# A change to a kernel

A Trainium2 kernel in Tile. Each change is traced through the code before it is run; then its result is given, and at the end why.

## The inputs

From the reference program:

~~~python
D_MODEL = 1024
BATCH = 1
SEQ = 1024
DEPTH = 2
N_MIXERS = 2
EPS = 1e-6
A_EXPAND = 2
A_WIDTH = A_EXPAND * D_MODEL
A_CHUNK = 128
A_HEADS = 16
A_HEAD_DIM = A_WIDTH // A_HEADS
B_GROUPS = ((128, 1), (512, 4), (2048, 16))
B_N_GROUPS = len(B_GROUPS)
B_HEADS = 16
B_HEAD_DIM = 64
B_WIDTH = B_HEADS * B_HEAD_DIM
B_QKV = B_N_GROUPS * 3 * B_WIDTH
B_TOTAL_HEADS = B_N_GROUPS * B_HEADS
REL_BUCKETS = 32
REL_EXACT = 8
REL_MAX_DISTANCE = 1024
N_A_LAYERS = (DEPTH + 1) // 2
N_B_LAYERS = DEPTH // 2
NEG_INF = -1e30
DEPTH_2 = 1
N_META = 16
CHUNK = 128
PAD = CHUNK - N_META
HEAD_DIM = 64
SB_HEADS = 4
SB_W = SB_HEADS * HEAD_DIM
SSD_HEADS = 8
SSD_W = SSD_HEADS * HEAD_DIM
SSD_GROUPS = 2
SSD_STATE = 128
SSD_CONV = 4
SSD_CONV_DIM = SSD_W + 2 * SSD_GROUPS * SSD_STATE
HG_HEADS = 4
HG_DK = 64
HG_DV = 64
HG_W = HG_HEADS * HG_DV
D_MIX = SB_W + SSD_W + HG_W
D_FF = 4 * D_MODEL
TINY = 1e-30
_first_inputs = second_inputs
_narrow_inputs = second_inputs
def setup_inputs(seed=0):
    out = dict(first_inputs(seed))
    for name, value in second_inputs(seed + 1).items():
        if name != "x":
            out[name + "_2"] = value
    return out
def setup_inputs(seed=0):
    import zlib
    import numpy as np
    out = dict(_drawn_inputs(seed))
    spreads = {}
    factors = {'ssd_D_2': 29.437}
    for name, (base, spread) in spreads.items():
        noise = np.random.default_rng([zlib.crc32(name.encode()), seed]).standard_normal(out[name].shape)
        drawn = base * np.exp(spread * noise) if base else spread * noise
        out[name] = jnp.asarray(drawn.astype(out[name].dtype))
    for name, factor in factors.items():
        out[name] = (out[name] * factor).astype(out[name].dtype)
    return out
~~~

## The kernel

This version passes the check below. Parts that the changes do not touch are left out, as marked.

~~~python
from contextlib import ExitStack
import math
import numpy as np
import concourse.bass as bass
import concourse.tile as tile
from concourse import mybir
from concourse._compat import with_exitstack
F32 = mybir.dt.float32
F32R = mybir.dt.float32r
AF = mybir.ActivationFunctionType
ALU = mybir.AluOpType
PSUM = bass.MemoryType.PSUM
D = 1024
S = 1024
KT = 8
HALF = 512
NM = 16
EPS = 1e-6
BW = (383, 511, 127)
PHASES = {
    "A": ({"!": 0, "e": 3, "d": 6, "h": 2, "a": 16, "b": 16, "g": 4, "j": 2, "f": 2}, (4, 0),
          {"yo0": "b", "x0": "b", "yo1": "a", "x1": "a", "acc": "d", "nf": "e", "sq": "h"}),
    "B": ({"!": 0, "z": 5, "b": 13, "d": 5, "g": 4, "a": 12, "c": 3, "f": 4, "k": 6}, (4, 0),
          {"A": "a", "D": "b", "B": "b", "C": "c", "E": "z", "G": "g", "H": "d", "I": "k", "J": "z", "K": "f", "L": "d",
           "yo0": "a", "x0": "aaaaffff", "yo1": "b", "x1": "bbbbbddd", "acc": "z", "nf": "z", "sq": "z", "ld": "cg"}),
    "M": ({"x": 16, "l": 6, "y": 1, "t": 1, "n": 4, "p": 2, "q": 4, "s": 12, "!": 0}, (2, 2), {
        "SQ": "s", "VT": "s", "Q": "q", "R": "l", "ER": "n", "GM": "n", "P": "p", "S1": "l", "S3": "n", "ST": "t",
        "LF": "s", "KT": "s", "VV": "s", "LFM": "l", "HS": "n", "YH": "x", "QH": "x", "YS": "y",
        "x0": "x", "x1": "x", "acc": "y", "nf": "l", "sq": "p", "ld": "q"}),
    "F": ({"x": 16, "r1": 16, "r0": 16, "t": 3, "!": 0}, (4, 0), {}),
}
class Kern:
    def __init__(self, ctx, tc, a, out, stop=None):
        self.ctx, self.tc, self.nc = ctx, tc, tc.nc
        self.a, self.out, self.stop = a, out, stop
        self.pools = None
        pool = lambda name, bufs, **kw: ctx.enter_context(tc.tile_pool(name=name, bufs=bufs, **kw))
        self.gconst = pool("gconst", 1)
        self.wp = pool("w", 1)
        self.hl = pool("hl", 16)
        self.dram = pool("dram", 1, space=bass.MemoryType.DRAM)
        nc = self.nc
        c = self.gconst.tile([128, 128], F32, name="ident")
        nc.sync.dma_start(out=c, in_=a["ident"])
        self.ident = c
        self.ones128 = self.gconst.tile([128, 128], F32, name="ones128")
        nc.vector.memset(self.ones128, 1.0)
        self.dtr = self.gconst.tile([128, 9, 8], F32, name="dtr")
        nc.vector.memset(self.dtr, 0.0)
        self.gmlp = self.gconst.tile([128, KT], F32, name="gmlp")
        nc.sync.dma_start(out=self.gmlp, in_=a["gmlp"])
        self.mhalf = self.gconst.tile([128, 1], F32, name="mhalf")
        nc.vector.memset(self.mhalf, -0.5)
        self.ones = self.ones128[:, 0:1]
        ctx.callback(lambda: self.pools.close())
    def u(self, b, shape=(128, HALF), dt=F32, name="u"):
        b = self.roles.get(b, b)
        return self.bins[b].tile(list(shape), dt, tag="bin", name=name)
    def ux(self, kind, k, name):
        b = self.roles[kind]
        return self.u(b[k % len(b)], name=name)
    def phase(self, name):
        if self.pools is not None:
            self.pools.close()
        self.pools = ExitStack()
        pool = lambda n, bufs, **kw: self.pools.enter_context(self.tc.tile_pool(name=n + name, bufs=bufs, **kw))
        bins, (psb, pzb), self.roles = PHASES[name]
        self.bins = {}
        for b, n in bins.items():
            if b == "!":
                self.const = pool("const", 1)
            else:
                self.bins[b] = pool("bin_" + b, n)
        self.small = pool("small", 2)
        self.ps = pool("ps", psb, space=PSUM)
        self.pz = pool("pz", pzb, space=PSUM) if pzb else None
        self.pa = pool("pa", 8 - psb - pzb, space=PSUM)
    def weight(self, blk, hi_bufs=3, n=1024):
        nc, wp = self.nc, self.wp
        raw = wp.tile([128, n], F32, tag="wraw", name="wraw", bufs=2)
        nc.sync.dma_start(out=raw, in_=blk)
        hi = wp.tile([128, n], F32R, tag="whi", name="whi", bufs=hi_bufs)
        lo = wp.tile([128, n], F32R, tag="wlo", name="wlo", bufs=hi_bufs)
        nc.scalar.activation(out=hi, in_=raw, func=AF.Copy)
        nc.vector.tensor_tensor(out=lo, in0=raw, in1=hi.bitcast(F32), op=ALU.subtract)
        return hi, lo
    def mm3(self, out, lh, ll, rh, rl, start, stop):
        mm = self.nc.tensor.matmul
        mm(out, lhsT=lh, rhs=rh, start=start, stop=False)
        mm(out, lhsT=lh, rhs=rl, start=False, stop=False)
        mm(out, lhsT=ll, rhs=rh, start=False, stop=stop)
    def split(self, hl, f, eng=None):
        nc = self.nc
        nc.scalar.activation(out=hl[0], in_=f, func=AF.Copy)
        (eng or nc.vector).tensor_tensor(out=hl[1], in0=f, in1=hl[0].bitcast(F32), op=ALU.subtract)
    def rsqrt(self, r, a, n):
        nc = self.nc
        p = a.shape[0]
        e = self.mhalf[0:p].to_broadcast([p, n])
        nc.gpsimd.tensor_tensor(out=r, in0=a, in1=e, op=ALU.pow)
        t = self.small.tile([128, n], F32, tag="rst%d" % n, name="rst")[0:p]
        for _ in range(2):
            nc.vector.tensor_tensor(out=t, in0=r, in1=r, op=ALU.mult)
            nc.vector.scalar_tensor_tensor(out=t, in0=t, scalar=-0.5, in1=a, op0=ALU.mult, op1=ALU.mult)
            nc.vector.scalar_tensor_tensor(out=r, in0=t, scalar=1.5, in1=r, op0=ALU.add, op1=ALU.mult)
    def rstd_row(self, acc):
        nc = self.nc
        col = self.pa.tile([128, 4], F32, tag="pa", name="col")
        for t in range(4):
            nc.tensor.matmul(col[:, t:t + 1], lhsT=acc[:, t * 128:(t + 1) * 128], rhs=self.ones, start=True, stop=True)
        a = self.small.tile([128, 4], F32, tag="rsa", name="rsa")
        nc.vector.tensor_scalar(out=a, in0=col, scalar1=1.0 / D, scalar2=EPS, op0=ALU.mult, op1=ALU.add)
        r = self.small.tile([128, 4], F32, tag="rsr", name="rsr")
        self.rsqrt(r, a, 4)
        row = self.pa.tile([128, HALF], F32, tag="pa", name="row")
        for t in range(4):
            nc.tensor.matmul(row[:, t * 128:(t + 1) * 128], lhsT=r[:, t:t + 1].to_broadcast([128, 128]),
                             rhs=self.ident, is_transpose=True, start=True, stop=True)
        return row
    def sumsq(self, acc, x, first, eng):
        nc = self.nc
        if first:
            nc.scalar.activation(out=acc, in_=x, func=AF.Square)
        else:
            sq = self.u("sq", name="sq")
            nc.scalar.activation(out=sq, in_=x, func=AF.Square)
            eng.tensor_tensor(out=acc, in0=acc, in1=sq, op=ALU.add)
    def prenorm(self, x, g, hT, meta=None):
        nc = self.nc
        acc = self.u("acc", name="acc")
        for k in range(KT):
            self.sumsq(acc, x[k], k == 0, nc.gpsimd)
        row = self.rstd_row(acc)
        for k in range(KT):
            f = self.u("nf", name="nf")
            nc.vector.scalar_tensor_tensor(out=f, in0=x[k], scalar=g[:, k:k + 1], in1=row, op0=ALU.mult, op1=ALU.mult)
            n = 0 if meta is None else NM
            h = self.hl.tile([128, 2, n + HALF], F32R, tag="hl", name="hT")
            self.split((h[:, 0, n:], h[:, 1, n:]), f, nc.gpsimd if k % 2 else nc.vector)
            if n:
                self.split((h[:, 0, 0:n], h[:, 1, 0:n]), meta[:, k])
            hT.append(h)
    def colvec(self, name, n):
        t = self.const.tile([128, n], F32, name=name)
        self.nc.sync.dma_start(out=t, in_=self.a[name])
        return t
    def layer_a(self, done):
        nc, tc, a = self.nc, self.tc, self.a
        gpre = self.colvec("gpre0", KT)
        gpost = self.colvec("gpost0", KT)
        hT = [[], []]
        load_x = self.loader(a["xT"])
        for half in range(2):
            self.prenorm([load_x(half, k) for k in range(KT)], gpre, hT[half])
        self.bias_tables()
        st = self.const.tile([128, 8, 4, 6], F32, tag="st", name="st")
        mv = self.const.tile([128, 8, 2], F32, tag="mv", name="mv")
        v = {}
        for cb in range(8):
            w = [self.weight(a["wa_v"][cb, j]) for j in range(2)]
            for t in range(8):
                if cb % 2 == 0:
                    v[t, cb // 2] = self.u("ab"[cb // 4], name="v")
                ps = self.ps.tile([128, 256], F32, tag="ps", name="vps")
                for k in range(KT):
                    l = hT[t // 4][k][:, :, (t % 4) * 128:(t % 4 + 1) * 128]
                    rh, rl = (w[k // 4][i].rearrange("p (k n) -> p k n", k=4)[:, k % 4] for i in range(2))
                    self.mm3(ps, l[:, 0], l[:, 1], rh, rl, k == 0, k == KT - 1)
                nc.scalar.activation(out=v[t, cb // 2][:, (cb % 2) * 256:(cb % 2 + 1) * 256], in_=ps, func=AF.Gelu_apprx_tanh)
                if cb % 2:
                    nc.vector.bn_stats(out=st[:, t, cb // 2], in_=v[t, cb // 2])
        for t in range(8):
            nc.vector.bn_aggr(out=mv[:, t], in_=st[:, t])
        va = self.const.tile([128, 8], F32, tag="va", name="va")
        nc.vector.tensor_scalar(out=va, in0=mv[:, :, 1], scalar1=EPS, scalar2=None, op0=ALU.add)
        vr = self.const.tile([128, 8], F32, tag="vr", name="vr")
        self.rsqrt(vr, va, 8)
        wsc, sg, y = {}, {}, {}
        def spatial(c, half):
            if half == 0:
                gb = [self.u("g", name="gb") for _ in range(2)]
                for i in range(2):
                    nc.sync.dma_start(out=gb[i], in_=a["vn"][c:c + 1, i].to_broadcast([128, HALF]))
                bs = self.u("j", (128, 4, 128), name="bs")
                nc.sync.dma_start(out=bs, in_=a["bs"][c:c + 1].to_broadcast([128, 4, 128]))
                ws = self.u("f", name="ws")
                nc.sync.dma_start(out=ws, in_=a["ws"][c])
                wsc[c] = gb, bs, ws
            gb, bs, ws = wsc[c]
            sps = [self.pa.tile([128, HALF], F32, tag="pa", name="sps") for _ in range(4)]
            for t in range(4):
                tt = half * 4 + t
                vt = v[tt, c]
                nc.vector.tensor_scalar(out=vt, in0=vt, scalar1=mv[:, tt, 0:1], scalar2=vr[:, tt:tt + 1],
                                        op0=ALU.subtract, op1=ALU.mult)
                nc.vector.tensor_tensor(out=vt, in0=vt, in1=gb[0], op=ALU.mult)
                nc.gpsimd.tensor_tensor(out=vt, in0=vt, in1=gb[1], op=ALU.add)
                for h in range(4):
                    s = slice(h * 128, (h + 1) * 128)
                    nc.tensor.matmul(sps[h][:, t * 128:(t + 1) * 128], lhsT=vt[:, s], rhs=ws[:, s], start=True, stop=True)
            for h in range(4):
                u = self.u("ab"[c // 2], name="sg")
                nc.vector.tensor_tensor(out=u.rearrange("p (c q) -> p c q", c=4), in0=sps[h].rearrange("p (c q) -> p c q", c=4),
                                        in1=bs[:, h:h + 1, :].to_broadcast([128, 4, 128]), op=ALU.add)
                sg[c * 4 + h, half] = u
        def ug(hd):
            gt = {}
            for part in range(2):
                wh, wl = self.weight(a["wa_ug"][part, hd])
                for half in range(2):
                    ps = self.ps.tile([128, HALF], F32, tag="ps", name="ups")
                    for k in range(KT):
                        s = slice(k * 128, (k + 1) * 128)
                        self.mm3(ps, wh[:, s], wl[:, s], hT[half][k][:, 0], hT[half][k][:, 1], k == 0, k == KT - 1)
                    gt[part, half] = self.u("d", name="gt")
                    nc.scalar.activation(out=gt[part, half], in_=ps, func=AF.Silu if part else AF.Gelu_apprx_tanh)
            for half in range(2):
                nc.vector.tensor_tensor(out=gt[0, half], in0=gt[0, half], in1=gt[1, half], op=ALU.mult)
            return gt
        def fin(hd, gt):
            for half in range(2):
                nc.vector.tensor_tensor(out=sg[hd, half], in0=sg[hd, half], in1=gt[0, half], op=ALU.mult)
                y[half, hd] = sg[hd, half]
        gt0 = ug(0)
        spatial(0, 0)
        spatial(0, 1)
        fin(0, gt0)
        for hd in range(1, 16):
            c, j = divmod(hd, 4)
            fin(hd, ug(hd))
            if j in (1, 2) and c < 3:
                spatial(c + 1, j - 1)
        for _ in self.out_proj(a["wa_out"], 2, lambda half, k: y[half, k], gpost, load_x, done):
            pass
    def out_proj(self, w, npc, gety, gpost, getx, done):
        nc = self.nc
        yh, o, acc, xs = {}, {}, {}, {}
        def splits(half):
            for k in range(npc * KT):
                t = self.hl.tile([128, 2, HALF], F32R, tag="hl", name="yh")
                self.split((t[:, 0], t[:, 1]), gety(half, k))
                yh[half, k] = t
        def mtile(half, m, ws=None):
            ps = self.ps.tile([128, HALF], F32, tag="ps", name="ops")
            for j in range(npc):
                wh, wl = ws or self.weight(w[m, j])
                for k in range(KT):
                    s = slice(k * 128, (k + 1) * 128)
                    t = yh[half, j * KT + k]
                    self.mm3(ps, wh[:, s], wl[:, s], t[:, 0], t[:, 1], j == 0 and k == 0, j == npc - 1 and k == KT - 1)
            if gpost is None:
                o[half, m] = getx(half, m)
                nc.vector.tensor_tensor(out=o[half, m], in0=o[half, m], in1=ps, op=ALU.add)
                return
            if m == 6:
                xs[half] = [getx(half, i) for i in range(KT)]
            u = self.ux("yo%d" % half, m, "yo")
            nc.scalar.activation(out=u, in_=ps, func=AF.Copy)
            if m == 0:
                acc[half] = self.u("acc", name="acc")
            self.sumsq(acc[half], u, m == 0, nc.vector)
            o[half, m] = u
        def post(half):
            if gpost is None:
                return done(half, [o[half, m] for m in range(KT)])
            x = xs.pop(half)
            row = self.rstd_row(acc[half])
            for m in range(KT):
                u = o[half, m]
                nc.vector.scalar_tensor_tensor(out=u, in0=u, scalar=gpost[:, m:m + 1], in1=row, op0=ALU.mult, op1=ALU.mult)
                nc.vector.tensor_tensor(out=x[m], in0=x[m], in1=u, op=ALU.add)
            done(half, x)
        both = npc == 1 and gpost is not None
        splits(0)
        ws = self.weight(w[0, 0]) if both else None
        mtile(0, 0, ws)
        if both:
            splits(1)
            mtile(1, 0, ws)
        yield
        for m in range(1, KT):
            mtile(0, m)
            yield
        if not both:
            splits(1)
        if npc == 2:
            mtile(1, 0)
        post(0)
        for m in range(0 if gpost is None else 1, KT):
            mtile(1, m)
            yield
        post(1)
    def loader(self, src, kind=None):
        def get(half, k):
            t = self.ux(kind or "x%d" % half, k, "ld")
            self.nc.sync.dma_start(out=t, in_=src[k, :, half * HALF:(half + 1) * HALF])
            return t
        return get
    def exp_ln(self):
        self.tc.keep_in_program_order(self.nc.scalar.preload_act_table_set("natural_log_exp_and_others"))
    def bias_tables(self):
        nc, a = self.nc, self.a
        tab = self.const.tile([33, 48], F32, name="tab")
        nc.vector.memset(tab, 1.0)
        nc.sync.dma_start(out=tab[0:32], in_=a["rel_bias"])
        self.btab = []
        for g in range(3):
            w, rows = BW[g], (128, 128, 64)[g]
            oh = self.u("g", name="oh")[0:33, 0:w]
            nc.sync.dma_start(out=oh, in_=a["bucket%d" % g])
            ps = self.pa.tile([16, w], F32, tag="pa", name="bps")
            nc.tensor.matmul(ps, lhsT=tab[:, 16 * g:16 * g + 16], rhs=oh, start=True, stop=True)
            e = self.u("g", name="be")[0:16, 0:w]
            nc.scalar.activation(out=e, in_=ps, func=AF.Copy)
            d = self.dram.tile([16, rows, w], F32, name="btab%d" % g)
            nc.sync.dma_start(out=d, in_=e.unsqueeze(1).to_broadcast([16, rows, w]))
            self.btab.append(d.rearrange("h q w -> h (q w)"))
    def bias_tile(self, t, g, hp, j):
        w, rows = BW[g], (128, 128, 64)[g]
        base = 128 if (g, j) == (1, 0) else 0
        src = self.btab[g][2 * hp:2 * hp + 2, base:base + rows * (w - 1)].rearrange("h (q w) -> q h w", w=w - 1)[:, :, 0:t.shape[2]]
        for i in range(128 // rows):
            self.nc.sync.dma_start(out=t[i * rows:(i + 1) * rows], in_=src)
    def layer_b(self, hT, x_dram, done):
        nc, a = self.nc, self.a
        gpost = self.colvec("gpost1", KT)
        self.halves = self.const.tile([128, 2], F32, name="halves")
        nc.sync.dma_start(out=self.halves, in_=a["halves"])
        y_dram = self.dram.tile([KT, 128, S], F32, name="y_dram")
        DIL = (1, 4, 16)
        def order(g, half):
            r = []
            if g == 0:
                r.append((half, lambda d: d, lambda p: p))
            elif g == 1:
                for b in range(2):
                    r.append((b, lambda d: d.rearrange("p (r j i) -> p j r i", r=2, j=2)[:, half],
                              lambda p, b=b: p.rearrange("p (i r) -> p r i", r=4)[:, 2 * b:2 * b + 2]))
            else:
                for b in range(2):
                    r.append((b, lambda d: d.rearrange("p (r j l) -> p j r l", r=8, j=2)[:, half],
                              lambda p, b=b: p.rearrange("p (l r) -> p r l", r=16)[:, 8 * b:8 * b + 8]))
            return r
        def project(*parts):
            ws = [self.weight(w) for w, _ in parts]
            for half in range(2):
                for (wh, wl), (_, fn) in zip(ws, parts):
                    ps = self.ps.tile([128, HALF], F32, tag="ps", name="bps")
                    for k in range(KT):
                        s = slice(k * 128, (k + 1) * 128)
                        self.mm3(ps, wh[:, s], wl[:, s], hT[half][k][:, 0], hT[half][k][:, 1], k == 0, k == KT - 1)
                    fn(half, ps)
        def qk(g, hp, which, scale):
            if g == 2:
                d = [self.u("A", name="qk") for _ in range(2)]
                def evac(half, ps):
                    for b, dv, sv in order(g, half):
                        nc.scalar.activation(out=dv(d[b]), in_=sv(ps), func=AF.Copy, scale=scale)
            else:
                d = [[self.u("A", dt=F32R, name="qk") for _ in range(2)] for _ in range(2)]
                def evac(half, ps):
                    for b, dv, sv in order(g, half):
                        nc.scalar.activation(out=dv(d[b][0]), in_=sv(ps), func=AF.Copy, scale=scale)
                        nc.vector.scalar_tensor_tensor(out=dv(d[b][1]), in0=sv(ps), scalar=scale, in1=dv(d[b][0].bitcast(F32)),
                                                       op0=ALU.mult, op1=ALU.subtract)
            return d, (a["wb"][hp, g * 3 + which], evac)
        def values(g, hp):
            if g == 0:
                vf = [self.u("C", name="vf") for _ in range(3)]
                nc.gpsimd.memset(vf[0][:, 0:64], 0.0)
                nc.gpsimd.memset(vf[2][:, 64:128], 0.0)
                def evac(half, ps):
                    nc.scalar.activation(out=vf[half][:, 64:512], in_=ps[:, 0:448], func=AF.Copy)
                    nc.scalar.activation(out=vf[half + 1][:, 0:64], in_=ps[:, 448:512], func=AF.Copy)
            else:
                vf = [self.u("C", name="vf") for _ in range(2)]
                def evac(half, ps):
                    for b, dv, sv in order(g, half):
                        nc.scalar.activation(out=dv(vf[b]), in_=sv(ps), func=AF.Copy)
            return vf, (a["wb"][hp, g * 3 + 2], evac)
        def by_keys(vf):
            vt = []
            for q in range(len(vf)):
                m = 1 if q == 2 else 4
                ps = self.pa.tile([128, 4, 128], F32, tag="pa", name="vtp")
                for i in range(m):
                    nc.tensor.transpose(ps[:, i], vf[q][:, i * 128:(i + 1) * 128], self.ident)
                t = self.u("B", (128, 4, 128), name="vt")
                nc.vector.tensor_copy(out=t[:, 0:m], in_=ps[:, 0:m])
                vt.append(t)
            return vt
        def attend(g, hp, q, k, vt):
            og = [self.u("D", name="og") for _ in range(2)]
            st = {n: self.small.tile([128, 2, 8], F32, tag=n, name=n, bufs=3) for n in ("lse", "den", "mn", "rd")}
            mn, den, rd, lse = st["mn"], st["den"], st["rd"], st["lse"]
            nj = 2 if g == 1 else 1
            W = (256, 256, 64)[g]
            bt = [self.u("E", (128, 2, W), name="bt") for _ in range(nj)]
            for j in range(nj):
                self.bias_tile(bt[j], g, hp, j)
            nu = 4 if g == 2 else 2
            for b in range(2):
                po = self.pa.tile([128, HALF], F32, tag="pa", name="po")
                for u0 in range(0, 4, nu):
                    us = range(u0, u0 + nu)
                    gs = slice(4 * b + u0, 4 * b + u0 + nu)
                    lg = [self.pa.tile([128, nu, W], F32, tag="pa", name="lg") for _ in range(2)]
                    p = [self.u("G", (128, nu, W), name="p") for _ in range(2)]
                    for h in range(2):
                        r = slice(64 * h, 64 * h + 64)
                        for i in us:
                            un = 4 * b + i
                            out = lg[h][:, i - u0]
                            if g == 2:
                                for rr in range(2):
                                    c = slice(i * 128 + rr * 64, i * 128 + rr * 64 + 64)
                                    nc.tensor.matmul(out[64 * rr:64 * rr + 64], lhsT=q[b][r, c], rhs=k[b][r, c], start=True, stop=True)
                                continue
                            if g == 1:
                                spans = [(b, (i // 2) * 256, 256, 0)]
                            else:
                                w0, spans = 128 * un - 64, []
                                c, end = max(w0, 0), min(w0 + 256, S)
                                while c < end:
                                    e = min(end, (c // HALF + 1) * HALF)
                                    spans.append((c // HALF, c % HALF, e - c, c - w0))
                                    c = e
                            for kb, c, n, d in spans:
                                qs = slice(i * 128, (i + 1) * 128)
                                self.mm3(out[:, d:d + n], q[b][0][r, qs], q[b][1][r, qs], k[kb][0][r, c:c + n], k[kb][1][r, c:c + n], True, True)
                    for h in range(2):
                        for i in us:
                            un = 4 * b + i
                            lo = 64 if (g, un) == (0, 0) else 0
                            hi = 192 if (g, un) == (0, 7) else W
                            x = p[h][:, i - u0, lo:hi]
                            nc.vector.tensor_tensor_reduce(out=x, in0=lg[h][:, i - u0, lo:hi], in1=bt[i % nj][:, h, lo:hi], scale=1.0, scalar=3e38,
                                                           op0=ALU.add, op1=ALU.min, accum_out=mn[:, h, un:un + 1])
                            nc.scalar.activation(out=x, in_=x, func=AF.Exp, bias=mn[:, h, un:un + 1], scale=-1.0,
                                                 accum_out=den[:, h, un:un + 1])
                            if hi - lo < W:
                                nc.gpsimd.memset(p[h][:, i - u0, 0:64] if lo else p[h][:, i - u0, hi:W], 0.0)
                        nc.vector.reciprocal(out=rd[:, h, gs], in_=den[:, h, gs])
                        if g == 2:
# ... lines 445 to 456 left out
                        pt = self.pa.tile([128, nu, nk, 128], F32, tag="pa", name="pt")
# ... lines 458 to 473 left out
        def tok(g, b, d, p):
            if g == 0:
                return [(d[b], p)]
            if g == 1:
                v = p.rearrange("p (r j i) -> p j i r", r=2, j=2)
                return [(d[j].rearrange("p (i r) -> p i r", r=4)[:, :, 2 * b:2 * b + 2], v[:, j]) for j in range(2)]
            v = p.rearrange("p (r j l) -> p j l r", r=8, j=2)
            return [(d[j].rearrange("p (l r) -> p l r", r=16)[:, :, 8 * b:8 * b + 8], v[:, j]) for j in range(2)]
        def rows(g, lse):
            d = [self.u("I", name="lrow") for _ in range(2)]
            for b in range(2):
                ps = self.pa.tile([128, HALF], F32, tag="pa", name="rows")
# ... lines 486 to 497 left out
        def combine(hp, ogs, L, gt):
            sub = nc.vector if hp == 7 else nc.gpsimd
            for half in range(2):
                l = [L[g][half] for g in range(3)]
# ... lines 502 to 524 left out
        for hp in range(8):
# ... lines 526 to 528 left out
            def gate(half, ps):
                f = self.u("K", name="gate")
                nc.scalar.activation(out=f, in_=ps, func=AF.Abs)
                nc.scalar.activation(out=f, in_=f, func=AF.Exp, scale=-1.0)
                nc.scalar.activation(out=f, in_=f, func=AF.Ln, bias=1.0)
                nc.vector.scalar_tensor_tensor(out=f, in0=ps, scalar=0.0, in1=f, op0=ALU.min, op1=ALU.subtract)
                nc.scalar.activation(out=f, in_=f, func=AF.Exp)
                nc.vector.scalar_tensor_tensor(out=f, in0=ps, scalar=-1.0, in1=f, op0=ALU.mult, op1=ALU.mult)
                gt.append(f)
            ogs, L = [], []
            for g in range(3):
# ... lines 540 to 550 left out
                if g == 2 and hp < 7:
                    project((a["wb"][hp, 9], gate))
                with self.tc.high_priority():
                    og, lse = attend(g, hp, q, k, vt)
                if g == 2 and hp == 7:
# ... lines 556 to 558 left out
            combine(hp, ogs, L, gt)
        load_y = self.loader(y_dram, "ld")
        for _ in self.out_proj(a["wb_out"], 1, lambda half, k: y_last[half] if k == 7 else load_y(half, k), gpost, self.loader(x_dram), done):
            pass
    def constant(self, name, shape, dt=F32):
        t = self.const.tile(list(shape), dt, name=name)
        (self.nc.sync if dt == F32 else self.nc.gpsimd).dma_start(out=t, in_=self.a[name])
        return t
    def small_t(self, shape, name, dt=F32, bufs=1):
        return self.small.tile(list(shape), dt, tag="s_" + name, name=name, bufs=bufs)
    def rstd_wide(self, ss, n):
        nc = self.nc
        N = ss.shape[1]
        a = self.u("P", name="ra")[:, 0:N]
        r = self.u("P", name="rr")[:, 0:N]
        nc.vector.tensor_scalar(out=a, in0=ss, scalar1=-0.5 / n, scalar2=-0.5 * EPS, op0=ALU.mult, op1=ALU.add)
        nc.scalar.activation(out=r, in_=a, func=AF.Ln, scale=-2.0)
        nc.scalar.activation(out=r, in_=r, func=AF.Exp, scale=-0.5)
        for _ in range(2):
            nc.gpsimd.tensor_tensor(out=a, in0=a, in1=r, op=ALU.mult)
        nc.vector.scalar_tensor_tensor(out=r, in0=a, scalar=1.5, in1=r, op0=ALU.add, op1=ALU.mult)
        return r
    def store(self, dst, k, half, t):
        self.nc.sync.dma_start(out=dst[k, :, half * HALF:(half + 1) * HALF], in_=t)
    def mixers(self, hT, y_dram, out):
# ... lines 584 to 599 left out
        dtb = self.const.tile([128, 8], F32, name="dtb")
        nc.sync.dma_start(out=dtb, in_=a["dtb"].to_broadcast([128, 8]))
        alog = self.const.tile([128, 8], F32, name="alog")
        nc.sync.dma_start(out=alog, in_=a["alog"].to_broadcast([128, 8]))
        spill = self.dram.tile([8, 128, S], F32, name="spill")
        def project(w, meta=False):
            wh, wl = self.weight(w)
            for half, c0, c1 in ([(0, 0, 264), (0, 264, 528), (1, 0, 512)] if meta else [(0, 16, 528), (1, 0, 512)]):
                ps = self.ps.tile([128, c1 - c0], F32, tag="ps", name="pps")
                for k in range(KT):
                    s = slice(k * 128, (k + 1) * 128)
                    self.mm3(ps, wh[:, s], wl[:, s], hT[half][k][:, 0, c0:c1], hT[half][k][:, 1, c0:c1], k == 0, k == KT - 1)
                yield half, c0, ps
        def parts(half, c0, n, mt, tiles):
            if half == 1:
                return [(tiles[1], 0, n)]
            if c0 == 0:
                return [(mt, 0, NM), (tiles[0][:, 0:n - NM], NM, n)]
            return [(tiles[0][:, c0 - NM:c0 - NM + n], 0, n)]
        def by_tokens(ws, n, fn, lead=False):
            w = [self.weight(x, n=4 * n) for x in ws]
            for t in range(9):
                m = NM if t == 0 else 128
                pool, tag = ((self.pz, "pz") if lead and t % 2 else (self.ps, "ps"))
                ps = pool.tile([128, n], F32, tag=tag, name="tps")
# ... lines 625 to 631 left out
        def silu(out, x, f, eng):
            nc.scalar.activation(out=f, in_=x, func=AF.Abs)
            nc.scalar.activation(out=f, in_=f, func=AF.Exp, scale=-1.0)
            nc.scalar.activation(out=f, in_=f, func=AF.Ln, bias=1.0)
            nc.vector.scalar_tensor_tensor(out=f, in0=x, scalar=0.0, in1=f, op0=ALU.min, op1=ALU.subtract)
            nc.scalar.activation(out=f, in_=f, func=AF.Exp)
            for dst, s0, s1 in out:
                eng.tensor_tensor(out=dst, in0=x[:, s0:s1], in1=f[:, s0:s1], op=ALU.mult)
        xf, xm = [], []
        def conv_proj(i):
# ... lines 642 to 646 left out
            for half, c0, ps in project(a["w2"][8 + i], True):
# ... lines 648 to 658 left out
                prev = last
                silu(parts(half, c0, n, m, t), yc, self.u("Q", name="ys")[:, 0:n], nc.gpsimd)
                yield
        def gate_proj(i):
            for half, c0, ps in project(a["w2"][4 + i if i < 4 else 12 + i]):
                t = self.u("Q", name="zs")
                silu([(t, 0, HALF)], ps, t, nc.vector)
                self.store(spill, i, half, t)
                yield
        def load_gate(i, half, b="Q"):
            t = self.u(b, name="gl")
            nc.sync.dma_start(out=t, in_=spill[i, :, half * HALF:(half + 1) * HALF])
            return t
        def out_norm(o, gcol, key, gate=None):
            half, k = key
            sq = self.u("Q", name="osq")
            nc.scalar.activation(out=sq, in_=o, func=AF.Square)
            ss = self.pa.tile([128, HALF], F32, tag="pa", name="oss")
            nc.tensor.matmul(ss, lhsT=blk64, rhs=sq, start=True, stop=True)
            rs = self.rstd_wide(ss, 64)
            t = self.u("YS", name="ys")
# ... lines 680 to 688 left out
        def ev_v(t, m, ps):
            dst = vm if t == 0 else vt[(t - 1) // 2][:, (t - 1) % 2]
            nc.scalar.activation(out=dst, in_=ps[0:m, 0:256], func=AF.Copy)
            nc.vector.tensor_copy(out=dtr[0:m, t], in_=ps[0:m, 256:264])
        def sb_proj(p):
            r = []
            for which, g in ((0, qn), (1, kn)):
                hl = [[self.u("SQ", dt=F32R, name="sqk") for _ in range(2)] for _ in range(2)]
                mhl = [self.small_t((128, NM), "skm%d" % i, F32R, bufs=2) for i in range(2)] if which else None
                for half, c0, ps in project(a["w2"][2 * which + p], which == 1):
                    n = ps.shape[1]
                    f = self.u("Q", name="f")[:, 0:n]
                    sq = self.u("Q", name="sq")[:, 0:n]
                    nc.scalar.activation(out=f, in_=ps, func=AF.Copy)
                    nc.scalar.activation(out=sq, in_=ps, func=AF.Square)
                    ss = self.pa.tile([128, n], F32, tag="pa", name="ss")
                    nc.tensor.matmul(ss, lhsT=blk64, rhs=sq, start=True, stop=True)
                    rs = self.rstd_wide(ss, 64)
                    nc.vector.scalar_tensor_tensor(out=f, in0=f, scalar=g, in1=rs, op0=ALU.mult, op1=ALU.mult)
# ... lines 708 to 717 left out
        def sb_attend(p, half):
            (qhl, _), (khl, kmhl) = qk[p]
            o = self.pa.tile([128, HALF], F32, tag="pa", name="sbo")
            S2 = [self.pa.tile([128, HALF], F32, tag="pa", name="sbs") for _ in range(2)]
# ... lines 722 to 724 left out
            for c in list(range(4 * half + 3, -1, -1)) + [-1]:
                col = max(0, 128 * (c - 4 * half)) if c >= 0 else 0
                n = HALF - col
                diag = c >= 4 * half
                m = NM if c < 0 else 128
                last = c < 0
                for h in range(2):
                    r = slice(64 * h, 64 * h + 64)
                    z = self.pz.tile([128, n], F32, tag="pz", name="z")[0:m]
                    if c < 0:
                        kh, kl = kmhl[0][r], kmhl[1][r]
                    else:
                        cs = slice(c % 4 * 128, c % 4 * 128 + 128)
                        kh, kl = khl[c // 4][0][r, cs], khl[c // 4][1][r, cs]
                    self.mm3(z, kh, kl, qhl[half][0][r, col:], qhl[half][1][r, col:], True, True)
                    zs = self.u("S1", name="zs")[0:m, 0:n]
                    nc.scalar.activation(out=zs, in_=z, func=AF.Copy)
# ... lines 742 to 747 left out
                    if diag:
                        nc.gpsimd.tensor_tensor(out=nk[:, 0:128], in0=nk[:, 0:128], in1=upper.bitcast(F32), op=ALU.mult)
                    nh = [self.u("S3", dt=F32R, name="nh")[0:m, 0:n] for _ in range(2)]
                    self.split(nh, nk)
                    Sc = S2[h][0:m, col:]
                    nc.tensor.matmul(Sc, lhsT=lowd[0:m, 0:m], rhs=nh[0], start=False, stop=False, skip_group_check=True)
                    nc.tensor.matmul(Sc, lhsT=lowd[0:m, 0:m], rhs=nh[1], start=False, stop=True, skip_group_check=True)
# ... lines 755 to 758 left out
                    if diag:
                        nc.gpsimd.tensor_tensor(out=l[:, 0:128], in0=l[:, 0:128], in1=negup, op=ALU.add)
                    nc.scalar.activation(out=l, in_=l, func=AF.Exp)
                    v = vm if c < 0 else vt[c // 2][:, c % 2]
                    hc = slice((2 * p + h) * 64, (2 * p + h) * 64 + 64)
                    nc.tensor.matmul(o[64 * h:64 * h + 64, col:], lhsT=v[:, hc], rhs=l, start=False, stop=last)
                yield
            out_norm(o, on_sb[:, p:p + 1], (half, p))
            yield
        def ssd_prepare():
            T = {x: self.const.tile([128, 9, 8], F32, name="dt_" + x) for x in ("e", "s", "s2", "p", "dt", "ac", "we")}
            u, e, s_, s2, p_, dt = dtr, T["e"], T["s"], T["s2"], T["p"], T["dt"]
            V = nc.vector
# ... lines 772 to 787 left out
            ps = self.pa.tile([128, 72], F32, tag="pa", name="acp")
# ... lines 789 to 791 left out
        def ssd_chunk(T, state, c):
# ... lines 793 to 796 left out
            xp = self.pz.tile([128, 8, 64], F32, tag="pz", name="xp")[0:m]
# ... lines 798 to 801 left out
            bp = self.pz.tile([128, 256], F32, tag="pz", name="bp")[0:m]
# ... lines 803 to 807 left out
            for g in range(2):
                rp = self.pa.tile([128, 4, 128], F32, tag="pa", name="rp")
# ... lines 810 to 823 left out
                nc.vector.tensor_copy(out=x, in_=e[:, :, 127:128])
                nc.gpsimd.tensor_tensor(out=e, in0=e, in1=feat(6 + g).unsqueeze(1).to_broadcast([128, 4, 128]), op=ALU.mult)
                er.append(e)
                gm.append(w)
# ... lines 828 to 831 left out
            if c >= 0:
                yp = self.pa.tile([128, 4, 128], F32, tag="pa", name="yp")
                for g in range(2):
                    cb = self.pa.tile([128, 128], F32, tag="pa", name="cb")
# ... lines 836 to 844 left out
            up = self.pz.tile([128, 8, 64], F32, tag="pz", name="up")
# ... lines 846 to 854 left out
        def ssd_finish(half):
            for g in range(2):
                ss = self.pa.tile([128, HALF], F32, tag="pa", name="ss")
# ... lines 858 to 869 left out
        LN_TINY = float(np.log(np.float32(1e-30)))
        H = []
        def hg_proj():
# ... lines 873 to 876 left out
            def ev_f(t, m, ps):
                ps = ps[0:m]
                d = lfm if t == 0 else lf[(t - 1) // 2][:, (t - 1) % 2]
                k = kkm if t == 0 else kk[(t - 1) // 2][:, (t - 1) % 2]
                l = self.u("Q", name="hl")[0:m, 0:256]
                nc.scalar.activation(out=l, in_=ps, func=AF.Abs)
                nc.scalar.activation(out=l, in_=l, func=AF.Exp, scale=-1.0)
                nc.scalar.activation(out=l, in_=l, func=AF.Ln, bias=1.0)
                nc.vector.scalar_tensor_tensor(out=k, in0=ps, scalar=0.0, in1=l, op0=ALU.max, op1=ALU.add)
                nc.scalar.activation(out=k, in_=k, func=AF.Exp, scale=-1.0)
                nc.vector.scalar_tensor_tensor(out=d, in0=ps, scalar=0.0, in1=l, op0=ALU.min, op1=ALU.subtract)
                nc.gpsimd.tensor_scalar(out=d, in0=d, scalar1=LN_TINY, scalar2=None, op0=ALU.max)
            def ev_i(t, m, ps):
                d = vvm if t == 0 else vv[(t - 1) // 2][:, (t - 1) % 2]
                nc.scalar.activation(out=d, in_=ps[0:m], func=AF.Copy)
# ... lines 892 to 894 left out
        def hg_chunk(H, hst, c, yh, qh):
            L, K, V = H[0] if c < 0 else (x[c // 2][:, c % 2] for x in H[1:])
            m = NM if c < 0 else 128
            lh = self.hl.tile([128, 2, 256], F32R, tag="hl", name="lh")[0:m]
            self.split((lh[:, 0], lh[:, 1]), L)
            sp = self.pa.tile([128, 256], F32, tag="pa", name="sp")[0:m]
# ... lines 901 to 903 left out
            nc.scalar.activation(out=ke, in_=sp, func=AF.Exp)
            nc.gpsimd.tensor_tensor(out=ke, in0=ke, in1=K, op=ALU.mult)
            up = self.pa.tile([128, 2, 64], F32, tag="pa", name="hup")
            for h in range(4):
# ... lines 908 to 918 left out
            for mt in range(2):
                E = self.hl.tile([128, 2, 4, 128], F32, tag="hl", name="E")
                E = [E[:, j] for j in range(2)]
                for j in range(2):
                    ep = self.ps.tile([128, HALF], F32, tag="ps", name="ep")
# ... lines 924 to 926 left out
                kp = self.pa.tile([128, 128], F32, tag="pa", name="kp")
# ... lines 928 to 931 left out
                Ek = self.hl.tile([128, 2, 4, 128], F32, tag="hl", name="Ek")
# ... lines 933 to 939 left out
                op = self.pa.tile([128, 128], F32, tag="pa", name="op")
                nc.tensor.matmul(op, lhsT=hst[:, mt], rhs=E[1][:, 3], start=True, stop=False)
                for h in range(2):
                    r = slice(64 * h, 64 * h + 64)
                    sc = self.pz.tile([128, 288], F32, tag="pz", name="sc")
# ... lines 945 to 959 left out
                    ST = w[:, 256:384]
                    nc.gpsimd.tensor_tensor(out=ST.rearrange("p (b t) -> p b t", b=4), in0=d.unsqueeze(1).to_broadcast([128, 4, 32]),
                                            in1=bmask.unsqueeze(2).to_broadcast([128, 4, 32]), op=ALU.mult)
                    nc.vector.tensor_copy(out=ST[0:64, 64:128], in_=sc[0:64, 192:256])
# ... lines 964 to 971 left out
        def mix(main, fill, r):
            n = 0.0
            for _ in main:
                n += r
                while n >= 1.0:
                    n -= 1.0
                    next(fill, None)
        def ssd_part():
            T = ssd_prepare()
            state = self.u("ST", (128, 8, 64), name="state")
            for c in range(-1, 8):
                ssd_chunk(T, state, c)
                yield
            ssd_finish(0)
            yield
            ssd_finish(1)
        def hg_part(half):
            if half == 0:
                H[1:] = [self.u("ST", (128, 4, 128), name="hst")[:, 0:2]]
                hg_chunk(H[0], H[1], -1, None, None)
                yield
            qh = [load_gate(4 + i, half, "QH") for i in range(2)]
            yh = [self.u("YH", name="yh") for _ in range(2)]
            for c in range(4 * half, 4 * half + 4):
                hg_chunk(H[0], H[1], c, yh, qh)
                yield
            for mt in range(2):
                out_norm(yh[mt], on_hg[:, mt:mt + 1], (half, 6 + mt), 6 + mt)
# ... lines 1000 to 1004 left out
        lead, after = by_tokens(a["w2v"], 264, ev_v, True), sb_proj(0)
        for _ in range(5):
# ... lines 1007 to 1019 left out
        drain(fill)
        with self.tc.high_priority():
            drain(hg_part(0))
        mix(hg_part(1), out, 2.0)
        drain(out)
    def mlp(self, hT, x_dram):
        nc, a = self.nc, self.a
        x = [[None] * KT, [None] * KT]
        for half in range(2):
# ... lines 1029 to 1031 left out
        def up(g):
            r = [[None, None] for _ in range(4)]
            for ms in ([range(3), range(3, 4)] if g == 0 else [[m] for m in range(4)]):
                ws = [self.weight(a["w2_up"][4 * g + m, 0]) for m in ms]
                for half in range(2):
                    for (wh, wl), m in zip(ws, ms):
                        ps = self.ps.tile([128, HALF], F32, tag="ps", name="ups")
# ... lines 1039 to 1047 left out
        def down(g, r):
            for j in range(4):
                wh, wl = self.weight(a["w2_down"][g, j])
                for i in range(2):
                    m = 2 * j + i
                    for half in range(2):
                        ps = self.pa.tile([128, HALF], F32, tag="pa", name="dps")
# ... lines 1055 to 1065 left out
    def norm_meta(self, g):
        nc = self.nc
        xm = self.const.tile([128, KT, NM], F32, name="xmeta")
        nc.sync.dma_start(out=xm, in_=self.a["meta"])
        sq = self.const.tile([128, KT, NM], F32, name="sqmeta")
        nc.scalar.activation(out=sq, in_=xm, func=AF.Square)
        col = self.pa.tile([NM, 1], F32, tag="pa", name="mcol")
        for k in range(KT):
            nc.tensor.matmul(col, lhsT=sq[:, k], rhs=self.ones, start=k == 0, stop=k == KT - 1)
        v = self.const.tile([NM, 1], F32, name="mvar")
        nc.vector.tensor_scalar(out=v, in0=col, scalar1=1.0 / D, scalar2=EPS, op0=ALU.mult, op1=ALU.add)
        r = self.const.tile([NM, 1], F32, name="mrstd")
        self.rsqrt(r, v, 1)
        row = self.pa.tile([128, NM], F32, tag="pa", name="mrow")
        nc.tensor.matmul(row, lhsT=r.to_broadcast([NM, 128]), rhs=self.ident[0:NM, 0:NM], is_transpose=True, start=True, stop=True)
        nc.vector.tensor_tensor(out=xm, in0=xm, in1=g.unsqueeze(2).to_broadcast([128, KT, NM]), op=ALU.mult)
        nc.vector.tensor_tensor(out=xm, in0=xm, in1=row.unsqueeze(1).to_broadcast([128, KT, NM]), op=ALU.mult)
        return xm
    def norm_next(self, x, g, half, hT, x_dram, meta=None):
        self.prenorm(x, g, hT[half], meta)
        for k in range(KT):
            self.nc.sync.dma_start(out=x_dram[k, :, half * HALF:(half + 1) * HALF], in_=x[k])
    def dump(self, half, x):
        for k in range(KT):
            self.nc.sync.dma_start(out=self.out[k, :, half * HALF:(half + 1) * HALF], in_=x[k])
    def next_norm(self, g, name, meta=None):
        x_dram = self.dram.tile([KT, 128, S], F32, name=name)
        hT = [[], []]
        return hT, x_dram, lambda half, x: self.norm_next(x, g, half, hT, x_dram, None if half else meta)
    def run(self):
# ... lines 1096 to 1107 left out
        y_dram = self.dram.tile([KT, 128, S], F32, name="y2_dram")
        hT, x_dram, done = self.next_norm(self.gmlp, "x3_dram")
        self.mixers(hT2, y_dram, self.out_proj(self.a["w2_out"], 1, self.loader(y_dram, "ld"), None, self.loader(x2_dram),
                                               self.dump if self.stop == "m" else done))
        if self.stop == "m":
# ... lines 1113 to 1116 left out
def body(ctx, tc, a, out, stop=None):
    Kern(ctx, tc, a, out, stop).run()
def c_(x):
    return np.ascontiguousarray(x)
def blocks(w):
    k, m = w.shape
    return c_(w.reshape(k // 1024, 8, 128, m // 128, 128).transpose(3, 0, 2, 1, 4).reshape(m // 128, k // 1024, 128, 1024))
def cols(v):
    return c_(v.reshape(-1, 128).T)
def arrays(inp):
# ... lines 1127 to 1145 left out
    NEG = np.float32(-1e30)
# ... lines 1147 to 1192 left out
    r["vec2"] = c_(np.concatenate([g2("ssd_conv_w").reshape(4, 8, 128).transpose(2, 1, 0).reshape(128, 32), cols(g2("ssd_conv_b")),
                                   cols(g2("ssd_norm_w")), cols(np.repeat(g2("ssd_D"), 64)),
                                   f(np.arange(128)[:, None] // 32 == np.arange(4)[None]),
                                   np.tile(g2("sb_q_norm"), 2)[:, None], np.tile(g2("sb_k_norm"), 2)[:, None],
# ... lines 1197 to 1199 left out
def kernel(**inputs):
# ... lines 1201 to 1204 left out
    for name, a in arrays(inputs).items():
        feed["in_%s_dram" % name] = a
        aps[name] = nc.dram_tensor("in_%s_dram" % name, a.shape, F32, kind="ExternalInput").ap()
    out = nc.dram_tensor("out_0_dram", (KT, 128, S), F32, kind="ExternalOutput").ap()
    with tile.TileContext(nc, schedule_with_timeline_sim=True) as tc:
        body(tc, aps, out)
    r = run_bass_kernel_spmd(nc, [feed], core_ids=[0])
    return np.ascontiguousarray(r.results[0]["out_0_dram"].reshape(D, S).T)[None]
~~~

## The check

Each version is built for the chip and then run in the instruction-level simulator with its race detector on. The run must end, and the outputs must be finite and agree with the reference within bounds. A version can fail by a data race, a semaphore race, a deadlock, NaN or inf, wrong values, a read of memory that it has not written, or a refusal by the build. The simulator fills memory that was never written with NaN and refuses most reads of bytes that still belong to an earlier tile. Tile gives a tile its slot at its first write; tiles of one tag take their slots in the order in which the code first writes them, while other ready work may be reordered; a deadlock over slots is found when the kernel is built.

## Change 1, to the kernel above

~~~diff
--- before.py
+++ after.py
@@ -103,11 +103,12 @@
             nc.vector.tensor_tensor(out=t, in0=r, in1=r, op=ALU.mult)
             nc.vector.scalar_tensor_tensor(out=t, in0=t, scalar=-0.5, in1=a, op0=ALU.mult, op1=ALU.mult)
             nc.vector.scalar_tensor_tensor(out=r, in0=t, scalar=1.5, in1=r, op0=ALU.add, op1=ALU.mult)
-    def rstd_row(self, acc):
+    def rstd_row(self, *acc):
         nc = self.nc
         col = self.pa.tile([128, 4], F32, tag="pa", name="col")
         for t in range(4):
-            nc.tensor.matmul(col[:, t:t + 1], lhsT=acc[:, t * 128:(t + 1) * 128], rhs=self.ones, start=True, stop=True)
+            for i, x in enumerate(acc):
+                nc.tensor.matmul(col[:, t:t + 1], lhsT=x[:, t * 128:(t + 1) * 128], rhs=self.ones, start=i == 0, stop=i == len(acc) - 1)
         a = self.small.tile([128, 4], F32, tag="rsa", name="rsa")
         nc.vector.tensor_scalar(out=a, in0=col, scalar1=1.0 / D, scalar2=EPS, op0=ALU.mult, op1=ALU.add)
         r = self.small.tile([128, 4], F32, tag="rsr", name="rsr")
@@ -127,10 +128,10 @@
             eng.tensor_tensor(out=acc, in0=acc, in1=sq, op=ALU.add)
     def prenorm(self, x, g, hT, meta=None):
         nc = self.nc
-        acc = self.u("acc", name="acc")
+        acc = [self.u("acc", name="acc") for _ in range(2)]
         for k in range(KT):
-            self.sumsq(acc, x[k], k == 0, nc.gpsimd)
-        row = self.rstd_row(acc)
+            self.sumsq(acc[k % 2], x[k], k < 2, nc.gpsimd if k % 2 else nc.vector)
+        row = self.rstd_row(*acc)
         for k in range(KT):
             f = self.u("nf", name="nf")
             nc.vector.scalar_tensor_tensor(out=f, in0=x[k], scalar=g[:, k:k + 1], in1=row, op0=ALU.mult, op1=ALU.mult)
@@ -258,7 +259,8 @@
             nc.scalar.activation(out=u, in_=ps, func=AF.Copy)
             if m == 0:
                 acc[half] = self.u("acc", name="acc")
-            self.sumsq(acc[half], u, m == 0, nc.vector)
+            with self.tc.high_priority():
+                self.sumsq(acc[half], u, m == 0, nc.vector)
             o[half, m] = u
         def post(half):
             if gpost is None:
~~~

### Trace

1. The diff, hunk by hunk.
 - Hunk 1: `rstd_row(self, *acc)` takes several row tiles. The `col` matmuls (`pa` tag, one PSUM bank, [128,4] F32) now loop over `acc` inside each `t`, with `start=i == 0` and `stop=i == len(acc) - 1`.
 - Hunk 2: `prenorm` takes two tiles of role `acc` (each [128,512] F32, tag `bin` of whichever pool the role names). `sumsq` goes to `acc[k % 2]` with `first = k < 2`, and the add is on VectorE for even k and GpSimd for odd k.
 - Hunk 3: the `sumsq` in `out_proj` sits inside `tc.high_priority()`. No shape, tag or buffer changes.

2. Hunk 1, accumulation bits. With two tiles the PE order is t=0: acc0 (start), acc1 (stop); t=1: acc0 (start), acc1 (stop); up to t=3. All columns lie in one bank. The Trainium skill's PSUM page says a `first_mm` matmul clears the written-bits of its whole 2 KiB bank on the quadrants it writes, and leaves the data. Can the start of t=1 harm t=0? Column 0's group has already received both addends, and its data stays. The start of t=3 likewise comes after columns 0 to 2 are complete. Taken in code order, the sums are right. For the calls `self.rstd_row(acc[half])` in `post`, the tuple has one member, so start and stop are both True as before.

3. Hunk 1, operands. `x[:, t*128:(t+1)*128]` is F32 SBUF and `self.ones` is F32 [128,1]; the output is F32 PSUM of one column. These are the same operand kinds as the old line, so they are legal on TensorE.

4. Hunk 2, values. Trips: k=0 squares into acc0 and k=1 squares into acc1 (both `first`). k=2 squares into `sq` and VectorE adds to acc0; k=3 does the same on GpSimd for acc1. At k=7 acc1 gets its last add. Acc0 holds k=0,2,4,6 and acc1 holds 1,3,5,7; every tile is written in full before it is read, and together they hold all eight squares. GpSimd touches only SBUF here, so no engine rule is broken.

5. Hunk 2, slots, phase A. `"acc": "d"` with `"d": 6`; `gt` also lives there, four tiles per `ug`. At `layer_a`'s start two halves take 2+2 accs. When `post(0)` runs, `acc[0]` and `acc[1]` of `out_proj` exist and prenorm adds two: at most 4 of 6. `sq` is in `h` (2). Can k=3's `sq` block anything? Acc1 has its slot, so its add runs and frees `sq`. This phase closes.

6. Hunk 2, slots, phase B. `"acc": "z"`, `"z": 5`, shared with `nf`, `sq`, `E`, `J`. At `post(0)`: `acc[0]` frees after its `rstd_row`; `acc[1]` stays; prenorm's two accs make 3, leaving two slots for rotating `sq`, later `nf`. Each `sq` dies at its add, which needs only accs that already hold slots. The later `sq` tiles of half 1 come after those first writes in code order. Parts of `attend` and `combine` are left out, but the E and J tiles named in the printed lines come before `out_proj`. No cycle shows in the printed lines.

7. Hunk 2, slots, phase M. Does `prenorm` run while M's roles are active? `run` builds `done` from `self.next_norm(self.gmlp, "x3_dram")` and hands `out_proj(..., None, ..., done)` to `self.mixers`. With `gpost is None`, `post(half)` does `return done(half, ...)`, and that is `norm_next`, hence `prenorm`. The generator is consumed inside `mixers` (`mix(hg_part(1), out, 2.0)`, `drain(out)`), where roles such as `"Q"` and `"YS"` are looked up; only PHASES["M"] defines those two. The `phase` call itself is in an unseen part of `run`, but F has empty roles, so M is the only table that fits. There `"acc": "y"` and `"y": 1`.

8. So both accs compete for one slot. Acc0 takes it at k=0. Acc1's first write is the Square at k=1, and it needs acc0's release, which depends on all of acc0's accessors: the Square at k=0, the adds at k=2, 4, 6 and the four `col` matmuls. Could acc0 finish first if the scheduler moves ready work ahead? The `sq` tiles are in `"p"` with 2 slots, first written in code order k=2,3,4,5,6,7.
 - k=2: `sq` written, added to acc0, freed.
 - k=3: `sq` written, its add wants acc1, so it keeps its slot.
 - k=4: uses the other slot, added to acc0, freed.
 - k=5: written, its add wants acc1, so it keeps that slot.
 - k=6: no slot in `p`. Its add to acc0 cannot happen.

 Acc0 therefore never completes; it waits on `sq` slots held for acc1, and acc1 waits on acc0. The cycle is closed without any appeal to PE order.

9. A second closure of the same cycle: in `rstd_row` the t=0 matmul of acc1 precedes the t=1 matmul of acc0, both writing one `col` tile, and the language orders two TensorE instructions of one bank by queue. Acc0's last reader thus also stands behind acc1's first reader. Before the change, one acc per prenorm fitted the single slot, with `YS` tiles taking turns in it.

10. Hunk 3. High priority alters ordering preference only; the RAW, WAR and slot dependencies of `sumsq` are still tracked. In phase M it is not reached, since `gpost is None` returns earlier in `mtile`. In A and B `acc[half]` is one tile per half, and its `sq` needs only that tile. It adds no unordered access.

11. Weighing. Values, PSUM groups and engine rules hold, and phases A and B have slots enough. The fault met first is the single `y` slot of phase M: two accs that must live together, on every schedule. Since slot deadlocks are found when the kernel is built, the forecast is that the build reports a deadlock in the MLP-side prenorm inside `mixers`, before any simulation.

Verdict before the run: it deadlocks (chance of passing: 3 in 100).

### Result

The version deadlocked.

~~~text
DeadlockException: Deadlock detected!
Tile acc_25747 (needed by I-25749, InstActivation from kernel.py::124) is waiting for a slot of tag 'bin' of pool 'bin_yM' (bufs=1); all of that tag's slots are held by acc_25746.
Tile sq_25762 (needed by I-25763, InstActivation from kernel.py::127) is waiting for a slot of tag 'bin' of pool 'bin_pM' (bufs=2); all of that tag's slots are held by sq_25753, sq_25759.
Tile whi_26489 (needed by I-26491, InstActivation from kernel.py::84) is waiting for a slot of tag 'whi' (without tag= or offset=, a tile's tag is its name) of pool 'w' (bufs=3); all of that tag's slots are held by whi_26279, whi_26285, whi_26291.
Tile wraw_26627 (needed by I-26628, InstDMACopy from kernel.py::81) is waiting for a slot of tag 'wraw' (without tag= or offset=, a tile's tag is its name) of pool 'w' (bufs=2); all of that tag's slots are held by wraw_26487, wraw_26557.
If the tiles on a line above must be live at the same time, raise bufs= for their tag or give some of them another tag.
  line 1211, in kernel: with tile.TileContext(nc, schedule_with_timeline_sim=True) as tc:
~~~

## Trying a fix

Step 8 found this cycle: `acc_25747` is the second accumulator, shut out of `bin_yM` (bufs=1) by `acc_25746`; `sq_25753` and `sq_25759` fill `bin_pM` (bufs=2), stopping `sq_25762`. The `whi` and `wraw` lines are further blocked requests. A second slot must be supplied; idle bin `t` costs no space.

~~~diff
--- before.py
+++ after.py
@@ -27,5 +27,5 @@
         "SQ": "s", "VT": "s", "Q": "q", "R": "l", "ER": "n", "GM": "n", "P": "p", "S1": "l", "S3": "n", "ST": "t",
         "LF": "s", "KT": "s", "VV": "s", "LFM": "l", "HS": "n", "YH": "x", "QH": "x", "YS": "y",
-        "x0": "x", "x1": "x", "acc": "y", "nf": "l", "sq": "p", "ld": "q"}),
+        "x0": "x", "x1": "x", "acc": "yt", "nf": "l", "sq": "p", "ld": "q"}),
     "F": ({"x": 16, "r1": 16, "r0": 16, "t": 3, "!": 0}, (4, 0), {}),
 }
@@ -129,5 +129,5 @@
     def prenorm(self, x, g, hT, meta=None):
         nc = self.nc
-        acc = [self.u("acc", name="acc") for _ in range(2)]
+        acc = [self.ux("acc", i, "acc") for i in range(2)]
         for k in range(KT):
             self.sumsq(acc[k % 2], x[k], k < 2, nc.gpsimd if k % 2 else nc.vector)
~~~

In phase M the accumulators take `y` and `t`; A and B still take both from `d` and `z`. The printed `ST` tiles, `state` and `hst`, are used before `post(0)`, so `t` can come free. No SBUF is added. Left-out users of `t` remain a risk, as does a reordering of the interleaved `col` groups, which the deadlock would have hidden; both look unlikely. Chance of passing: 85 in 100.

The patched version passed the check.

The pass confirms that a second accumulator slot cures the fault, with all three hunks kept; the patched version was not run on a chip. It gives up nothing of the change, but the odd accumulator now waits for the `ST` tiles to release `t`. "idle bin `t`" was too strong: `state` and `hst` use that slot, and that it comes free by `post(0)` leaned partly on left-out lines; the run shows that sharing it passes the check. No run tested a hunk alone.

## Why change 1 failed

The rule that decides is the language's: a pool slot is reused only after every accessor of its tile, and tiles of one tag take their slots in code order. Before the change, `prenorm` kept one `acc` live at a time, so the single `y` slot was enough, and each `sq` could be added and released at once.

On a chip. The build stops while the instructions are being ordered, so no program exists and nothing reaches a chip.

The trace in hindsight. The forecast was right, and steps 7 and 8 decided it. Step 7 left the `phase` call in `run` unseen; the pool names ending in M settle it.

Step 9's second closure needs both accumulators to share a slot. The patched version keeps the same interleaved `col` matmuls and passes, so their queue order is no fault by itself. That closure also takes the queue to keep code order, which the failing build does not show: its message reports the cycle of step 8 and names no `col` matmul.

Step 6 speaks of "the E and J tiles named in the printed lines": `bt` is an E tile, but no printed line makes a J tile; only the table names that role. The failing build's message lists only M and weight pools, and the patched version's pass bears out that phases A and B have slots enough.

To carry over. When a change makes a helper hold more tiles of one role at once, look up that role's slot count in every phase that calls the helper, including calls made through a passed-in callback such as `done`.
